# A change to a kernel

A Trainium2 kernel in Tile. Each change is traced through the code before it is run; then its result is given, and at the end why.

## The inputs

From the reference program:

~~~python
D_MODEL = 1024
BATCH = 1
SEQ = 512
DEPTH = 1
RET_HEADS = 4
RET_DK = 128
RET_DV = 256
RET_CHUNK = 128
ROPE_BASE = 10000.0
MOBA_HEADS = 8
MOBA_DH = 64
MOBA_BLOCK = 256
MOBA_TOPK = 3
MOBA_QBLOCK = 64
FFN_HIDDEN = ((8 * D_MODEL + 3 * 256 - 1) // (3 * 256)) * 256
RET_QK = RET_HEADS * RET_DK
RET_V = RET_HEADS * RET_DV
MOBA_W = MOBA_HEADS * MOBA_DH
IN_SPLITS = (RET_QK, RET_QK, RET_V, RET_V, MOBA_W, MOBA_W, MOBA_W, D_MODEL, D_MODEL)
IN_COLS = sum(IN_SPLITS)
RMS_EPS = 1e-6
GN_EPS = 1e-5
NEG = -1e30
kernel_name = "hybrid_retention_moba_block"
_drawn_inputs = setup_inputs
def setup_inputs(seed: int = 0) -> dict:
    key = jax.random.key(seed)
    ks = jax.random.split(key, 12)
    def w(k, shape, fan_in):
        return jax.random.normal(k, shape, jnp.float32) * fan_in ** -0.5
    def gain(k, shape):
        return 1.0 + 0.02 * jax.random.normal(k, shape, jnp.float32)
    return {
        "x": jax.random.normal(ks[0], (BATCH, SEQ, D_MODEL), jnp.float32),
        "norm1_w": gain(ks[1], (DEPTH, D_MODEL)),
        "w_in": w(ks[2], (DEPTH, D_MODEL, IN_COLS), D_MODEL),
        "q_norm_w": gain(ks[3], (DEPTH, MOBA_DH)),
        "k_norm_w": gain(ks[4], (DEPTH, MOBA_DH)),
        "w_ret_out": w(ks[5], (DEPTH, RET_V, D_MODEL), RET_V),
        "w_moba_out": w(ks[6], (DEPTH, MOBA_W, D_MODEL), MOBA_W),
        "w_o": w(ks[7], (DEPTH, D_MODEL, D_MODEL), D_MODEL),
        "norm2_w": gain(ks[8], (DEPTH, D_MODEL)),
        "w_ffn_gate": w(ks[9], (DEPTH, D_MODEL, FFN_HIDDEN), D_MODEL),
        "w_ffn_up": w(ks[10], (DEPTH, D_MODEL, FFN_HIDDEN), D_MODEL),
        "w_ffn_down": w(ks[11], (DEPTH, FFN_HIDDEN, D_MODEL), FFN_HIDDEN),
    }
def setup_inputs(seed=0):
    import zlib
    import numpy as np
    out = dict(_drawn_inputs(seed))
    spreads = {}
    factors = {'norm1_w': 3.57, 'q_norm_w': 8.0, 'k_norm_w': 8.0, 'norm2_w': 4.235}
    for name, (base, spread) in spreads.items():
        noise = np.random.default_rng([zlib.crc32(name.encode()), seed]).standard_normal(out[name].shape)
        drawn = base * np.exp(spread * noise) if base else spread * noise
        out[name] = __import__('jax').numpy.asarray(drawn.astype(out[name].dtype))
    for name, factor in factors.items():
        out[name] = (out[name] * factor).astype(out[name].dtype)
    return out
~~~

## The kernel

This version passes the check below.

~~~python
from contextlib import ExitStack
import numpy as np
import concourse.bass as bass
import concourse.tile as tile
from concourse import mybir
from concourse._compat import with_exitstack
F32 = mybir.dt.float32
F32R = mybir.dt.float32r
BF = mybir.dt.bfloat16
AF = mybir.ActivationFunctionType
ALU = mybir.AluOpType
AX = mybir.AxisListType
P = 128
S = 512
D = 1024
KT = D // P
NT = S // P
RH = 4
RDK = 128
RDV = 256
MH = 8
MDH = 64
FH = 2816
FT = FH // P
RMS_EPS = 1e-6
GN_EPS = 1e-5
NEG = -1e30
C_RQ, C_RK, C_RV, C_RG, C_MQ, C_MK, C_MV, C_GA, C_GB = np.cumsum(
    [0, 512, 512, 1024, 1024, 512, 512, 512, 1024]).tolist()
PAIRS = 47
SINGLES = 5
AHEAD = (3, 4)
FAHEAD = (4, 6)
STARTERS = 2
EXTRA = 0
ORDER = (("rg", 0), ("rk", 0), ("rv", 0), ("gb", 0), ("rk", 1), ("rv", 1), ("rg", 1), ("gb", 1), ("b", 0), ("b", 1), ("ga", 0), ("a", 0), ("ga", 1), ("a", 1))
WRQ = (0, 0)
RLAG = (1, 2, 3)
SLAG = (1, 1, 1)
ROT = 1
LATE = 1
RNORM = 4
QKS = 4
RGATE = (2, 0)
SUMS = 2
ATT = (3, 5)
NLAG = 1
OAHEAD = (4, 6)
SLACK = 1000
MARGIN = 0
LLAG = 1
CHUNKS = (6, 8, 8)
LEADS = {6: 4, 8: 3}
K_ID, K_ONE, K_NEG, K_TRI, K_GM, K_GN, K_COS, K_SIN = 0, 128, 256, 384, 512, 528, 544, 1056
K_ALL = 1568
V_N1, V_N2, V_Q, V_K = 0, 8, 16, 17
V_ALL = 18
def weight_plan():
    units = []
    def feat(blocks):
        assert len(blocks) % 16 == 0
        for i in range(0, len(blocks), 16):
            units.append(("F", blocks[i:i + 16]))
    def group(name, col, kts):
        return [(name, k * P, col) for k in range(kts)]
    def wino(name1, col1, name2, col2):
        quarters = ((name1, col1, 0), (name2, col2, 0), (name2, col2, 4), (name1, col1, 4))
        units.append(("W", [(n, (k0 + k) * P, c + i * P) for n, c, k0 in quarters for i in (0, 1) for k in range(4)]))
    units += [("M", (C_MQ, 0)), ("M", (C_MQ, 4)), ("M", (C_MK, 0)), ("M", (C_MK, 4)), ("X", C_MV)]
    for name, i in ORDER:
        if name == "rg":
            units.append(("X", C_RG + 512 * i))
        elif name == "rv":
            units.append(("X", C_RV + 512 * i))
        elif name == "rk" and WRQ[i]:
            wino("w_in", C_RQ + 256 * i, "w_in", C_RK + 256 * i)
        elif name == "rk":
            feat(sum([group("w_in", c + (2 * i + h) * P, KT) for h in (0, 1) for c in (C_RQ, C_RK)], []))
        elif name == "a":
            feat(sum([group("w_ret_out", (4 * i + ct) * P, KT) for ct in range(4)], []))
        elif name == "b":
            feat(sum([group("w_moba_out", (4 * i + ct) * P, 4) for ct in range(4)], []))
        else:
            c = {"ga": C_GA, "gb": C_GB}[name] + 512 * i
            wino("w_in", c + 256, "w_in", c)
    feat(sum([group("w_o", ct * P, KT) for ct in range(KT)], []))
    for c in range(len(CHUNKS)):
        for f in chunk_tiles(c)[::2]:
            wino("w_ffn_gate", f * P, "w_ffn_up", f * P)
        feat([("w_ffn_down", f * P, ct * P) for ct, f in down_order(c) if ct is not None])
    return units
def chunk_tiles(c):
    return range(sum(CHUNKS[:c]), sum(CHUNKS[:c + 1]))
def down_order(c):
    fs = list(chunk_tiles(c))
    lead = LEADS[len(fs)]
    order = [(0, f) for f in fs[:2]] + [(None, None)] + [(0, f) for f in fs[2:-2]] + [(None, None)]
    order += [(ct, f) for ct in range(1, lead) for f in fs[:-2]]
    order += [(ct, f) for ct in range(lead) for f in fs[-2:]]
    return order + [(ct, f) for ct in range(lead, KT) for f in fs]
WFIRST, WLAST = ("B11", "B21", "T1", "B22", "T2"), ("T3", "T4")
WLOAD = {"B11": 0, "B21": 3, "B22": 2}
WNEXT = {"B11": ("T1", 1), "B22": ("T3", 1), "T2": ("T4", 3), "T1": ("T2", None)}
@with_exitstack
def hybrid_block(ctx: ExitStack, tc: tile.TileContext, wall, xin, cin, out):
    nc = tc.nc
    plan = weight_plan()
    NU = len(plan)
    cp = ctx.enter_context(tc.tile_pool(name="consts", bufs=1))
    sp = ctx.enter_context(tc.tile_pool(name="acts", bufs=SINGLES))
    bp = ctx.enter_context(tc.tile_pool(name="pairs", bufs=PAIRS))
    tp = ctx.enter_context(tc.tile_pool(name="small", bufs=2))
    dp = ctx.enter_context(tc.tile_pool(name="spill", bufs=1, space=bass.MemoryType.DRAM))
    pp = ctx.enter_context(tc.tile_pool(name="psum", bufs=8, space=bass.MemoryType.PSUM))
    ctx.enter_context(tc.manual_schedule())
    def act(name, dt=F32):
        return sp.tile([P, 512], dt, name=name, tag="a")
    def big(name, dt=F32):
        return bp.tile([P, 1024], dt, name=name, tag="b")
    def halves(name, dt=F32):
        t = big(name, dt)
        return t[:, :512], t[:, 512:]
    def small(name, n, bufs=2):
        return tp.tile([P, n], F32, name=name, tag=name, bufs=bufs)
    uid = [0]
    def nm(s):
        uid[0] += 1
        return f"{s}_{uid[0]}"
    def main_ps():
        return pp.tile([P, 512], F32, name=nm("pm"), tag="bank")
    def side_ps():
        return pp.tile([P, 512], F32, name=nm("ps"), tag="bank")
    A = nc.scalar
    load = {"pe": 0.0, "dve": 0.0}
    class Paced:
        def __init__(self, engine, cost):
            self.engine, self.cost = engine, cost
        def __getattr__(self, name):
            f = getattr(self.engine, name)
            def call(out, *args, **kw):
                self.cost(max(x.free_size() for x in (out, *args) if hasattr(x, "free_size")))
                return f(out, *args, **kw)
            return call
    def dve_cost(n):
        load["dve"] += 70 + 1.08 * n
    def pe_cost(n):
        load["pe"] += max(n, 128) * 0.42
    V, T = Paced(nc.vector, dve_cost), Paced(nc.tensor, pe_cost)
    class Piece:
        def __init__(self, high, low, hlag, llag):
            self.high, self.low, self.h, self.l = high, low, None, None
            self.hlag, self.llag, self.age = hlag, hlag + llag, 0
            self.due()
        def due(self):
            if self.h is None and self.age >= self.hlag:
                self.h = self.high()
            if self.l is None and self.age >= self.llag:
                self.l = self.low(self.h)
            return self.l is not None
        def step(self):
            self.age += 1
            return self.due()
        def finish(self):
            while not self.step():
                pass
        def __getitem__(self, idx):
            self.finish()
            return self.h[idx], self.l[idx]
    later_q = []
    def later(n, f):
        later_q.append([n, f])
    def later_step():
        for e in later_q:
            e[0] -= 1
        while any(e[0] <= 0 for e in later_q):
            e = next(e for e in later_q if e[0] <= 0)
            later_q.remove(e)
            e[1]()
    raw, chunk_of = {}, {}
    pieces = {}
    porder, loads = [], []
    chunk, over = 0, []
    for u, (kind, _) in enumerate(plan):
        w = kind in "WX"
        chunk_of[u] = chunk
        loads += [(u, q, chunk + c) for q, c in (WLOAD.items() if w else ((i, i) for i in range(2)))]
        chunk += 4 if w else 2
        if w:
            mine = [(u, q) for q in WFIRST]
            porder += mine[:1] + over[:1] + mine[1:3] + (over[1:] + mine[3:] if over else mine[:2:-1])
            over = [(u, q) for q in WLAST]
        else:
            porder += over + [(u, q) for q in range(2)] * (u >= STARTERS)
            over = []
    wstate = {"next": 0, "live": 0, "cap": AHEAD, "load": 0}
    wwait = []
    def load_w(parts=1):
        if wstate["load"] >= len(loads):
            return []
        u, q, c = loads[wstate["load"]]
        wstate["load"] += 1
        t = raw[u, q] = big(f"raw{u}_{q}")
        n = 1024 // parts
        def part(i):
            s = slice(i * n, (i + 1) * n)
            nc.sync.dma_start(t[:, s], wall[c, :, s])
        return [lambda i=i: part(i) for i in range(parts)]
    def used(r):
        u, q = r
        if q == "B22" and (u, "T2") not in made:
            return
        t = raw.pop(r)
        if q not in WNEXT:
            for f in load_w():
                f()
            return
        q, c = WNEXT[q]
        if c is None:
            V.tensor_tensor(t, t, raw[u, "B22"], ALU.add)
            made.add((u, q))
            if (u, "B22") in split_w:
                used((u, "B22"))
        else:
            nc.gpsimd.dma_start(t, wall[chunk_of[u] + c], accum_op=ALU.add)
        raw[u, q] = t
    made, split_w = set(), set()
    def piece_emit():
        u, q = r = porder[wstate["next"]]
        wstate["next"] += 1
        wstate["live"] += 1
        src = raw[r]
        def high():
            h = big(f"wh{u}_{q}", F32R)
            A.copy(h, src)
            return h
        def low(h):
            l = big(f"wl{u}_{q}", F32R)
            V.tensor_tensor(l, src, h.bitcast(F32), ALU.subtract)
            split_w.add(r)
            used(r)
            return l
        p = Piece(high, low, 0, LLAG)
        pieces[u, q] = p
        wwait.append(p)
    def ready(u, q):
        return (u, q) in raw and (q != "T1" or (u, "B22") in raw)
    def advance(n):
        later_step()
        for p in list(wwait):
            if p.step():
                wwait.remove(p)
        load["dve"] = max(load["dve"], load["pe"] - SLACK)
        for _ in range(n):
            if wstate["next"] < len(porder) and ready(*porder[wstate["next"]]) and (
                    wstate["live"] < wstate["cap"][0] or (
                    wstate["live"] < wstate["cap"][1] and load["dve"] < load["pe"] - MARGIN)):
                piece_emit()
    def piece(u, q):
        while (u, q) not in pieces:
            for p in list(wwait):
                if p.step():
                    wwait.remove(p)
            if ready(*porder[wstate["next"]]):
                piece_emit()
        return pieces[u, q]
    def piece_done(u, q):
        wstate["live"] -= 1
        del pieces[u, q]
    def blk(u, i, n=1):
        q, j = divmod(i, 8)
        return piece(u, q)[:, j * P:(j + n) * P]
    def mm3(ps, st, mv, start, stop, skip=False):
        (sh, sl), (mh, ml) = st, mv
        T.matmul(ps, lhsT=sh, rhs=mh, start=start, stop=False, skip_group_check=skip)
        T.matmul(ps, lhsT=sh, rhs=ml, start=False, stop=False, skip_group_check=skip)
        T.matmul(ps, lhsT=sl, rhs=mh, start=False, stop=stop, skip_group_check=skip)
    waiting = []
    def settle():
        for p in list(waiting):
            if p.step():
                waiting.remove(p)
    def split(name, src, scale=None, lag=0):
        lows = []
        def high():
            h, l = halves(name, F32R)
            lows.append(l)
            if scale is None:
                A.copy(h, src)
            else:
                A.activation(h, src, AF.Copy, scale=scale)
            return h
        def low(h):
            l = lows[0]
            if scale is None:
                V.tensor_tensor(l, src, h.bitcast(F32), ALU.subtract)
            else:
                V.scalar_tensor_tensor(l, src, scale, h.bitcast(F32), ALU.mult, ALU.subtract)
            return l
        p = Piece(high, low, lag, SLAG[2])
        waiting.append(p)
        return p
    def rsqrt(name, v, n, bufs=2):
        s = small(name + "_s", n)
        y = small(name + "_y", n, bufs)
        t = small(name + "_t", n)
        A.activation(s, v, AF.Sqrt)
        V.reciprocal(y, s)
        V.tensor_tensor(t, y, y, ALU.mult)
        V.tensor_tensor(t, t, v, ALU.mult)
        V.tensor_scalar(t, t, -0.5, 1.5, ALU.mult, ALU.add)
        V.tensor_tensor(y, y, t, ALU.mult)
        return y
    warm = cp.tile([P, 1], F32, name="warm")
    V.memset(warm, 1.0)
    A.activation(warm, warm, AF.Sqrt)
    vec = cp.tile([P, V_ALL], F32, name="vec")
    cst = cp.tile([P, K_COS], F32, name="cst")
    xv, xt, first = big("xv"), {}, []
    xt[0] = xv[:, V_ALL:V_ALL + S]
    for k in range(0, KT, 2):
        xt[k + 1], xt[k + 2] = halves(f"x{k}")
        first += load_w(2)
    nc.sync.dma_start(xv[:, :V_ALL + S], xin[:, :V_ALL + S])
    first[0]()
    for k in range(1, KT):
        nc.sync.dma_start(xt[k], xin[:, V_ALL + k * S:V_ALL + (k + 1) * S])
        first[k]()
    nc.sync.dma_start(cst[:, :K_TRI], cin[:, :K_TRI])
    nc.sync.dma_start(cst[:, K_TRI:], cin[:, K_TRI:K_COS])
    cs = big("cs")
    nc.sync.dma_start(cs, cin[:, K_COS:K_ALL])
    cosT, sinT = cs[:, :512], cs[:, 512:]
    ident = cst[:, K_ID:K_ID + P]
    tri = cst[:, K_TRI:K_TRI + P]
    ones = cst[:, K_ONE:K_ONE + P]
    def two(x):
        return x.rearrange("p (u c) -> p u c", u=2)
    class Wino:
        def __init__(self, name):
            self.name, self.m, self.src = name, {}, {}
        def put(self, m, k, src, scale=None):
            if k % 2 == 0:
                self.m[m, k // 2] = halves(f"{self.name}{m}{k}", F32R)
            h, l = (x[:, (k % 2) * 256:(k % 2) * 256 + 256] for x in self.m[m, k // 2])
            if scale is None:
                A.copy(h, src)
            else:
                src, x = src
                A.activation(h, x, AF.Copy, scale=scale)
            return lambda: V.tensor_tensor(l, src, h.bitcast(F32), ALU.subtract)
        def add(self, k, f):
            lo, hi = slice(0, 256), slice(256, 512)
            if k < 4:
                self.src[k] = f
                s = act(nm("ws"))
                V.tensor_tensor(s[:, lo], f[:, lo], f[:, hi], ALU.subtract)
                a = self.put("S3", k, s[:, lo])
                b = self.put("A11", k, f[:, lo])
                a()
                b()
            else:
                k -= 4
                g = self.src.pop(k)
                s, s4 = act(nm("ws")), act(nm("ws"))
                V.tensor_tensor(s[:, lo], f[:, hi], g[:, hi], ALU.subtract)
                a = self.put("S1", k, s[:, lo])
                V.scalar_tensor_tensor(s[:, hi], s[:, lo], -1.0, g[:, lo], ALU.mult, ALU.subtract)
                b = self.put("S2", k, s[:, hi])
                a()
                V.scalar_tensor_tensor(s4[:, lo], s[:, hi], -1.0, f[:, lo], ALU.mult, ALU.subtract)
                a = self.put("A12", k, f[:, lo])
                b()
                b = self.put("S4", k, s4[:, lo])
                a()
                a = self.put("A22", k, f[:, hi])
                b()
                a()
        def sums(self, f):
            lo, hi = ([x[:, :, c:c + 256] for x in f] for c in (0, 256))
            s = {}
            def step(m, j, a, b):
                def go():
                    t = s[m, j] = act(nm("ws"))
                    if isinstance(a, str):
                        V.scalar_tensor_tensor(two(t), two(s[a, j]), -1.0, b, ALU.mult, ALU.subtract)
                    else:
                        V.tensor_tensor(two(t), a, b, ALU.subtract)
                    h, l = self.m[m, j] = halves(f"{self.name}{m}{j}", F32R)
                    A.copy(h, t)
                    return lambda: V.tensor_tensor(l, t, h.bitcast(F32), ALU.subtract)
                return go
            todo = [step("S1", j, hi[j + 2], hi[j]) for j in (0, 1)]
            todo += [step("S2", j, "S1", lo[j]) for j in (0, 1)]
            todo += [step("S4", j, "S2", lo[j + 2]) for j in (0, 1)]
            todo += [step("S3", j, lo[j], hi[j]) for j in (0, 1)]
            return todo
        def __call__(self, m, k):
            c = slice((k % 2) * 256, (k % 2) * 256 + 256)
            return tuple(x[:, c] for x in self.m[m, k // 2])
    hW, mw, hf = Wino("h"), {}, {}
    acc1 = act("acc1")
    for k in range(KT):
        if k % 2 == 0:
            hf[k // 2] = big(f"hf{k}")
        f = two(hf[k // 2])[:, k % 2]
        n1 = xv[:, V_N1 + k:V_N1 + k + 1]
        V.tensor_scalar(f, xt[k], n1, None, ALU.mult)
        c = slice(k % 2 * 512, k % 2 * 512 + 512)
        if k % 2 == 0:
            wh, wl = big(f"mh{k}", F32R), big(f"ml{k}", F32R)
        w = raw[k // 4, k // 2 % 2][:, c]
        m = ("A11", "A21") if k < 4 else ("A12", "A22")
        lows = [hW.put(m[0], k % 4, (f[:, :256], xt[k][:, :256]), n1)]
        A.copy(wh[:, c], w)
        lows.append(hW.put(m[1], k % 4, (f[:, 256:], xt[k][:, 256:]), n1))
        lows[0]()
        V.tensor_tensor(wl[:, c], w, wh[:, c].bitcast(F32), ALU.subtract)
        lows[1]()
        mw[k] = (wh[:, c], wl[:, c])
        if k % 2 == 1:
            used((k // 4, k // 2 % 2))
        if k == 0:
            A.activation(acc1, xt[k], AF.Square)
        else:
            sq = act(nm("sq"))
            A.activation(sq, xt[k], AF.Square)
            V.tensor_tensor(acc1, acc1, sq, ALU.add)
    V.tensor_copy(vec, xv[:, :V_ALL])
    sums = hW.sums([two(hf[j]) for j in range(4)])
    identb = cp.tile([P, P], BF, name="identb")
    negb = cp.tile([P, P], BF, name="negb")
    def row_factor(name, accs):
        ps = side_ps()
        for t in range(NT):
            for i, a in enumerate(accs):
                T.matmul(ps[:, 2 * t:2 * t + 2], lhsT=a[:, t * P:(t + 1) * P], rhs=ones[:, 0:2],
                         start=i == 0, stop=i == len(accs) - 1)
        v = small(name + "_v", NT)
        V.tensor_scalar(v, ps[:, 0:2 * NT].rearrange("p (t c) -> p t c", c=2)[:, :, 0], 1.0 / D, RMS_EPS,
                        ALU.mult, ALU.add)
        return rsqrt(name, v, NT, 1)
    def row_bcast(name, r, then=None):
        dg = []
        def diag():
            for t in range(NT):
                d = tp.tile([P, P], F32, name=nm("dg"), tag="dg", bufs=4)
                V.tensor_scalar(d, ident, st[r][:, t:t + 1], None, ALU.mult)
                dg.append(d)
        def spread():
            ps = side_ps()
            for t in range(NT):
                T.matmul(ps[:, t * P:(t + 1) * P], lhsT=ones, rhs=dg[t], start=True, stop=True)
            st[name] = act(name)
            A.copy(st[name], ps)
            if then:
                then()
        return [diag, None, spread]
    st = {}
    bg = []
    def run_bg(n):
        for _ in range(n):
            if bg:
                f = bg.pop(0)
                if f:
                    f()
            settle()
    cur = [0]
    def tok_double(mov, evac):
        pss = [main_ps() for _ in range(NT)]
        lows = []
        for k in range(KT):
            for t in range(NT):
                m = ("A11", "A21", "A12", "A22")[k // 4 * 2 + t // 2]
                mm3(pss[t], tuple(x[:, t % 2 * P:t % 2 * P + P] for x in hW(m, k % 4)), mov(k), k == 0, k == KT - 1)
            advance(1)
            for l in lows:
                l()
            lows = [sums.pop(0)() for _ in range(SUMS) if sums and k < KT - 1 and cur[0]]
            run_bg(1)
        for t in range(NT):
            evac(t, pss[t])
        cur[0] += 2
    wpend = []
    def feat_blocks(blocks, nbg=1):
        pos = 0
        banks = {}
        for b in blocks:
            if callable(b):
                b()
                continue
            g, moving, first, last, evac = b
            if first:
                banks[g] = main_ps()
            u = cur[0] + pos // 16
            mv = moving()
            if isinstance(mv, list):
                for i, m in enumerate(mv):
                    mm3(banks[g][:, i * 256:(i + 1) * 256], blk(u, pos % 16), m, first and i == 0, last, True)
            else:
                mm3(banks[g], blk(u, pos % 16), mv, first, last)
            pos += 1
            if pos % 4 == 0:
                if pos % 8 == 0:
                    piece_done(u, (pos - 1) % 16 // 8)
                advance(1)
            elif pos % 2 == 0:
                later_step()
            if last:
                evac(banks.pop(g))
            if pos % 4 == 0:
                run_bg(nbg)
        assert pos % 16 == 0
        cur[0] += pos // 16
    def feat_section(groups, nbg=1):
        feat_blocks([(i, lambda k=k, m=m: m(k), k == 0, k == n - 1, e)
                     for i, (n, m, e) in enumerate(groups) for k in range(n)], nbg)
    wpend = []
    def wino_finish():
        if wpend:
            wpend.pop(0)()
    def wino_prod(w, u, bank, m, q, start, stop, out):
        pc = piece(u, q)
        tok = plan[u][0] == "X"
        for i in (0, 1):
            for k in range(4):
                if tok:
                    st, mv = tuple(x[:, i * P:(i + 1) * P] for x in w(m, k)), pc[:, k * 256:(k + 1) * 256]
                else:
                    st, mv = pc[:, (4 * i + k) * P:(4 * i + k + 1) * P], w(m, k)
                mm3(bank[:, i * 256:(i + 1) * 256], st, mv, start and i == k == 0, stop and k == 3, True)
            if i == 1:
                piece_done(u, q)
            advance(1)
            if i == 1:
                later(1, lambda: out(bank))
            run_bg(1)
    def wino_unit(w, ev):
        u = cur[0]
        cur[0] += 1
        X = main_ps()
        wino_prod(w, u, X, "A11", "B11", True, False, ev.p1)
        wino_finish()
        Z = main_ps()
        wino_prod(w, u, Z, "A12", "B21", True, True, ev.c11)
        Y = main_ps()
        wino_prod(w, u, Y, "S1", "T1", True, False, ev.p5)
        def second():
            wino_prod(w, u, Y, "S4", "B22", False, True, ev.c12 if alone else lambda y: None)
        def both(x):
            ev.u2(x)
            if not alone:
                later(1, lambda: ev.c12(Y))
        alone = not wpend
        wino_finish()
        if not alone:
            second()
        wino_prod(w, u, X, "S2", "T2", False, False, both)
        if alone:
            second()
        assert not wpend
        wpend.append(lambda: wino_prod(w, u, X, "S3", "T3", False, False, ev.c22))
        wpend.append(lambda: wino_prod(w, u, X, "A22", "T4", False, True, ev.c21))
    class Quarters:
        def __init__(self, out):
            self.out, self.a, self.b = out, big(nm("qa")), big(nm("qb"))
        def p1(self, x):
            A.copy(self.a[:, :512], x)
        def p5(self, y):
            A.activation(self.a[:, 512:], y, AF.Copy, scale=-1.0)
        def u2(self, x):
            A.activation(self.b[:, :512], x, AF.Copy, scale=-1.0)
        def c11(self, z):
            a = self.a[:, :512]
            V.tensor_tensor(a, z, a, ALU.add)
            later(1, lambda: self.out(0, 0, a))
        def c12(self, y):
            b = self.b[:, :512]
            V.tensor_tensor(b, b, y, ALU.subtract)
            later(1, lambda: self.out(0, 1, b))
        def c22(self, x):
            self.free, b = self.a[:, 512:], self.b[:, 512:]
            V.tensor_tensor(b, self.free, x, ALU.subtract)
            later(1, lambda: self.out(1, 1, b))
        def c21(self, x):
            self.out(1, 0, x)
    mqT, mkT = {}, {}
    r1 = {}
    ss = cp.tile([P, 2, NT, MH], F32, name="ss")
    qraw, kraw = {}, {}
    def qk_evac(i, tiles):
        def f(t, ps):
            if t % 2 == 0:
                tiles[t], tiles[t + 1] = halves(nm("qk"))
            sq = act(nm("sqh"))
            A.copy(tiles[t], ps)
            A.activation(sq, ps, AF.Square)
            V.tensor_reduce(ss[:, i, t, :], sq.rearrange("p (h d) -> p h d", d=MDH), AX.X, ALU.add)
        return f
    def qk_scales():
        n = 2 * NT * MH
        v = small("ssv", n, 1)
        v4 = v.rearrange("p (a t h) -> p a t h", a=2, t=NT)
        V.tensor_tensor(v4, ss, st["r1sq"].unsqueeze(1).unsqueeze(3).to_broadcast([P, 2, NT, MH]), ALU.mult)
        V.tensor_scalar(v, v, 1.0 / MDH, RMS_EPS, ALU.mult, ALU.add)
        y = rsqrt("ssr", v, n, 1)
        y4 = y.rearrange("p (a t h) -> p a t h", a=2, t=NT)
        V.tensor_tensor(y4, y4, st["r1"].unsqueeze(1).unsqueeze(3).to_broadcast([P, 2, NT, MH]), ALU.mult)
        V.tensor_scalar(st["qs"], y[:, :NT * MH], MDH ** -0.5, None, ALU.mult)
        st["ks"] = y4[:, 1]
    def k_norm(t):
        rw = kraw[t].rearrange("p (h d) -> p h d", d=MDH)
        V.tensor_tensor(rw, rw, st["ks"][:, t, :].unsqueeze(2).to_broadcast([P, MH, MDH]), ALU.mult)
    def q_transpose(g):
        ps = side_ps()
        for t in range(NT):
            T.transpose(ps[:, t * P:(t + 1) * P], qraw[t][:, g * P:(g + 1) * P], ident)
        mqT[g] = split(f"mq{g}", ps, None, SLAG[0])
    def split_heads(name, src, scale, lag):
        H, L = big(name + "h", F32R), big(name + "l", F32R)
        own = [(slice(r * MDH, (r + 1) * MDH), slice(r * 512, (r + 1) * 512)) for r in (0, 1)]
        for x in (H, L):
            for p, c in own:
                nc.gpsimd.memset(x[p, 512 - c.start:1024 - c.start].bitcast(F32), 0.0)
        def high():
            for p, c in own:
                A.activation(H[p, c], src[p], AF.Copy, scale=scale[p])
            return H
        def low(h):
            for p, c in own:
                V.scalar_tensor_tensor(L[p, c], src[p], scale[p], H[p, c].bitcast(F32), ALU.mult, ALU.subtract)
            return L
        p = Piece(high, low, lag, SLAG[2])
        waiting.append(p)
        return p
    def k_transpose(g):
        ps = side_ps()
        for t in range(NT):
            T.transpose(ps[:, t * P:(t + 1) * P], kraw[t][:, g * P:(g + 1) * P], ident)
        mkT[g] = split_heads(f"mk{g}", ps, st["wqk"], SLAG[0])
    st["qs"] = cp.tile([P, NT * MH], F32, name="qs")
    def norm1_rows():
        V.tensor_copy(identb, ident)
        V.tensor_copy(negb, cst[:, K_NEG:K_NEG + P])
        st["r1"] = row_factor("r1", [acc1])
        st["r1sq"] = small("r1sq", NT, 1)
        V.tensor_tensor(st["r1sq"], st["r1"], st["r1"], ALU.mult)
        st["wqk"] = small("wqk", 1, 1)
        V.tensor_tensor(st["wqk"], vec[:, V_Q:V_Q + 1], vec[:, V_K:V_K + 1], ALU.mult)
    tok_double(lambda k: mw[k], qk_evac(0, qraw))
    bg.append(norm1_rows)
    for g in range(4):
        bg.append(lambda g=g: q_transpose(g))
    bg += row_bcast("r1b", "r1")
    def k_pieces(k):
        u, q = cur[0] + k // 4, k % 4 // 2
        x = piece(u, q)[:, k % 2 * 512:k % 2 * 512 + 512]
        if k % 2 == 1:
            piece_done(u, q)
        return x
    held = {}
    def k_mov(k):
        if k not in held:
            held[k] = k_pieces(k)
        return held[k]
    tok_double(k_mov, qk_evac(1, kraw))
    bg += [None] * QKS + [qk_scales]
    for t in range(NT):
        bg.append(lambda t=t: k_norm(t))
    for g in range(4):
        bg.append(lambda g=g: k_transpose(g))
    mv = {}
    def mv_out(pair, u, x):
        for i in (0, 1):
            t = 2 * pair + i
            if i == 0 and t not in mv:
                mv[t], mv[t + 1] = halves(f"mv{t}")
            A.activation(mv[t][:, u * 256:(u + 1) * 256], x[:, i * 256:(i + 1) * 256], AF.Copy,
                         scale=st["r1"][:, t:t + 1])
        if (pair, u) == (1, 0):
            for n in range(len(items) + ATT[1]):
                bg.append(lambda n=n: att_step(n))
    for _ in range(EXTRA):
        for f in load_w():
            f()
    wino_unit(hW, Quarters(mv_out))
    srg_ev = {}
    items = []
    for g in range(MH // 2):
        items += [(g, (0, 1), 0), None, (g, (0, 1), 1), None] + [(g, (r,), i) for i in (2, 3) for r in (0, 1)]
    att = {}
    def att_scores(g, heads, i):
        W, d, n = (i + 1) * P, slice(i * P, (i + 1) * P), len(heads)
        h = g * 2 + heads[0]
        kh, kl = (two(x)[:, heads[0]:heads[0] + n, :W] for x in mkT[g][:, :])
        ps = side_ps()[:, :n * W].rearrange("p (u c) -> p u c", u=n)
        mm3(ps, mqT[g][:, d], (kh, kl), True, False)
        T.matmul(ps[:, :, d], lhsT=identb, rhs=negb.unsqueeze(1).to_broadcast([P, n, P]), start=False, stop=True)
        mx, nb, l, rl = (small(x, 2, 6) for x in ("mx", "nb", "l", "rl"))
        V.tensor_reduce(mx[:, :n], ps, AX.X, ALU.max)
        q = st["qs"][:, i * MH + h:i * MH + h + n]
        V.scalar_tensor_tensor(nb[:, :n], mx[:, :n], -1.0, q, ALU.mult, ALU.mult)
        p = act(nm("p"))
        for x in range(n):
            A.activation(p[:, x * W:(x + 1) * W], ps[:, x], AF.Exp, bias=nb[:, x:x + 1], scale=q[:, x:x + 1],
                         accum_out=l[:, x:x + 1])
        def norm():
            V.reciprocal(rl[:, :n], l[:, :n])
            for x in range(n):
                o = p[:, x * W:(x + 1) * W]
                V.tensor_scalar(o, o, rl[:, x:x + 1], None, ALU.mult)
        later(NLAG, norm)
        att[g, heads, i] = p
    pT, PT = {}, (0, 512, 0, 256)
    def pt_tile(g, r, j):
        x = pT[g][r if j < 2 else 2]
        return x, PT[j] + (384 * r if j >= 2 else 0)
    def att_transpose(g, heads, i):
        p = att.pop((g, heads, i))
        W = (i + 1) * P
        ps = side_ps()
        for j in range(len(heads) * (i + 1)):
            T.transpose(ps[:, j * P:(j + 1) * P], p[:, j * P:(j + 1) * P], ident)
        if i == 0:
            pT[g] = [big(nm("pt")) for _ in range(3)]
        for x, r in enumerate(heads):
            y, a = ps[:, x * W:(x + 1) * W], pT[g][r]
            if i == 0:
                A.copy(a[:, :P], y)
                continue
            A.copy(a[:, i * P:i * P + 4 * P].rearrange("p (u c) -> p u c", c=P)[:, 0:4:3, :],
                   y[:, :2 * P].rearrange("p (u c) -> p u c", u=2))
            if i >= 2:
                b, o = pt_tile(g, r, 2)
                o += (i - 2) * P
                A.copy(b[:, o:o + W - 2 * P], y[:, 2 * P:])
    def att_values(g):
        ps = side_ps()
        for j in range(NT):
            for r in (0, 1):
                x, o = pt_tile(g, r, j)
                h = 2 * g + r
                T.matmul(ps[r * MDH:(r + 1) * MDH, j * P:], lhsT=mv[j][:, h * MDH:(h + 1) * MDH],
                         rhs=x[:, o:o + S - j * P], start=j == 0, stop=j == NT - 1, skip_group_check=True)
        del pT[g]
        moT[g] = split(f"moT{g}", ps, None, SLAG[0])
    def att_step(n):
        for f, lag in ((att_transpose, ATT[0]), (att_scores, 0)):
            if 0 <= n - lag < len(items) and items[n - lag]:
                f(*items[n - lag])
        m = n - ATT[1]
        if 0 <= m < len(items) and items[m] and items[m][1:] == ((1,), NT - 1):
            att_values(items[m][0])
    moT = {}
    srg = {}
    def rg_unit(n):
        def out(pair, i, x):
            if (pair, i) == (1, 0):
                A.copy(ev.free, x)
                x = ev.free
            srg[2 * n + i, pair] = x
            if (pair, i) == (1, 0):
                gates(n)
                ret_done("rg")
        ev = Quarters(out)
        wino_unit(hW, ev)
    ready_gates = []
    def gates(n):
        ready_gates.append(n)
        for m in (0, 1):
            if ready_gates.count(m) == 2:
                ready_gates[:] = [x for x in ready_gates if x != m]
                bg.extend([None] * RGATE[m] + [lambda h=2 * m + i, p=p: ret_gate(h, p) for i in (0, 1) for p in (0, 1)])
    due = ["rg", "rg", "rv", "rv"]
    def ret_done(name):
        due.remove(name)
        if not due:
            later(1, ret_finish)
    rT = {}
    class Two:
        def __init__(self, h, l):
            self.h, self.l = h, l
        def __getitem__(self, idx):
            return self.h[idx], self.l[idx]
    def rot_out(h0):
        def f(r, c, x):
            a, b = halves(nm("rot"))
            hf = RDK // 2
            if h0 is None:
                c, h = c
                V.tensor_tensor(a, x, cosT, ALU.mult)
                V.tensor_tensor(b[:hf], x[hf:], sinT[hf:], ALU.mult)
                V.tensor_tensor(b[hf:], x[:hf], sinT[:hf], ALU.mult)
                V.tensor_tensor(a, a, b, ALU.add)
                (rqT, rkT)[c][h] = split(f"r{c}_{h}", a, None, SLAG[1])
                return
            cos, sin = (y[:, r * 256:(r + 1) * 256].unsqueeze(1).to_broadcast([P, 2, 256]) for y in (cosT, sinT))
            V.tensor_tensor(two(a), two(x), cos, ALU.mult)
            V.tensor_tensor(two(b)[:hf], two(x)[hf:], sin[hf:], ALU.mult)
            V.tensor_tensor(two(b)[hf:], two(x)[:hf], sin[:hf], ALU.mult)
            V.tensor_tensor(a, a, b, ALU.add)
            if (c, h0) not in rT:
                H, L = big(f"rH{c}_{h0}", F32R), big(f"rL{c}_{h0}", F32R)
                rT[c, h0] = H, L
                for i in (0, 1):
                    s = slice(i * 512, (i + 1) * 512)
                    (rqT, rkT)[c][h0 + i] = Two(H[:, s], L[:, s])
            H, L = (two(y)[:, :, r * 256:(r + 1) * 256] for y in rT[c, h0])
            later(ROT, lambda: A.copy(H, two(a)))
            later(ROT + 1, lambda: V.tensor_tensor(L, two(a), H.bitcast(F32), ALU.subtract))
        return f
    rqT, rkT = {}, {}
    rv = {}
    def rv_out(h0):
        def f(pair, i, x):
            rv[h0 + i, pair] = split(f"rv{h0 + i}_{pair}", x, None, 0 if (pair, i) == (1, 0) else SLAG[1])
            if (pair, i) == (1, 0):
                a, b = ([lambda h=h, j=j: ret_scores(h, j) for j in range(NT)] for h in (h0, h0 + 1))
                v, w = ([lambda h=h, p=p: ret_values(h, p) for p in range(2)] for h in (h0, h0 + 1))
                bg.extend(a + b[:2] + [None, None] + v + b[2:] + [None] * 4 + w + [None])
                gates(h0 // 2)
                ret_done("rv")
        return f
    sk = small("sk", RH * NT, 1)
    V.tensor_tensor(sk.rearrange("p (h t) -> p h t", t=NT),
                    cst[:, K_GM:K_GM + 16].rearrange("p (h t) -> p h t", t=NT),
                    st["r1sq"].unsqueeze(1).to_broadcast([P, RH, NT]), ALU.mult)
    gq = small("gq", RH * NT, 1)
    V.tensor_tensor(gq.rearrange("p (h t) -> p h t", t=NT),
                    cst[:, K_GN:K_GN + 16].rearrange("p (h t) -> p h t", t=NT),
                    st["r1"].unsqueeze(1).to_broadcast([P, RH, NT]), ALU.mult)
    gq2 = small("gq2", RH * NT, 1)
    V.tensor_tensor(gq2, gq, gq, ALU.mult)
    sc, ro = {}, {}
    mvs = cp.tile([P, RH * NT, 2], F32, name="mvs")
    sc_off = {0: ("a", 0), 1: ("b", 0), 2: ("c", 0), 3: ("b", 384)}
    def ret_scores(h, j):
        n0 = min(j * P, 256)
        w = S - n0
        ps = side_ps()
        mm3(ps[:, :w], rkT[h][:, j * P:(j + 1) * P], rqT[h][:, n0:], True, True)
        key, off = sc_off[j]
        if off == 0:
            sc[h, key] = halves(nm("sc"), F32R)
        H, L = sc[h, key]
        d0 = j * P - n0
        s = sk[:, h * NT + j:h * NT + j + 1]
        tmp = tp.tile([P, P], F32, name=nm("dia"), tag="dg", bufs=4)
        rest = S - (j + 1) * P
        o, d = slice(off + P, off + P + rest), slice(off, off + P)
        def first():
            V.scalar_tensor_tensor(tmp, ps[:, d0:d0 + P], s, tri, ALU.mult, ALU.mult)
            if rest:
                A.activation(H[:, o], ps[:, d0 + P:w], AF.Copy, scale=s)
        def second():
            A.copy(H[:, d], tmp)
            if rest:
                V.scalar_tensor_tensor(L[:, o], ps[:, d0 + P:w], s, H[:, o].bitcast(F32), ALU.mult, ALU.subtract)
        later(RLAG[0], first)
        later(RLAG[1], second)
        later(RLAG[2], lambda: V.tensor_tensor(L[:, d], tmp, H[:, d].bitcast(F32), ALU.subtract))
    def ret_values(h, pair):
        ps = side_ps()
        for i in (2 * pair, 2 * pair + 1):
            c = (i % 2) * 256
            for j in range(i + 1):
                key, off = sc_off[j]
                o = off + (i - j) * P
                mm3(ps[:, c:c + 256], tuple(x[:, o:o + P] for x in sc[h, key]),
                    rv[h, j // 2][:, (j % 2) * 256:(j % 2) * 256 + 256], j == 0, j == i)
        def stats():
            for i in (0, 1):
                bs = tp.tile([P, 6], F32, name=nm("bs"), tag="bs", bufs=4)
                V.bn_stats(bs, ps[:, i * 256:(i + 1) * 256])
                V.bn_aggr(mvs[:, h * NT + 2 * pair + i, :], bs)
            if pair == 0:
                ro[h, 0], ro[h, 1] = halves(f"ro{h}")
            A.copy(ro[h, pair], ps)
        later(1, stats)
    def ret_stats():
        v = small("gnv", RH * NT, 1)
        V.tensor_tensor(v, mvs[:, :, 1], gq2, ALU.mult)
        V.tensor_scalar(v, v, GN_EPS, None, ALU.add)
        y = rsqrt("gn", v, RH * NT, 1)
        V.tensor_tensor(y, y, gq, ALU.mult)
        st["gn"] = y
        st["gb"] = b = small("gb", RH * NT, 1)
        V.scalar_tensor_tensor(b, mvs[:, :, 0], -1.0, y, ALU.mult, ALU.mult)
    def ret_gate(h, pair):
        x = srg[h, pair]
        sg = act(nm("sg"))
        for i in (0, 1):
            t = 2 * pair + i
            c = slice(i * 256, (i + 1) * 256)
            A.activation(sg[:, c], x[:, c], AF.Sigmoid, scale=st["r1"][:, t:t + 1])
        def gate():
            for i in (0, 1):
                t = 2 * pair + i
                c = slice(i * 256, (i + 1) * 256)
                V.scalar_tensor_tensor(x[:, c], x[:, c], st["r1"][:, t:t + 1], sg[:, c], ALU.mult, ALU.mult)
        later(1, gate)
    def ret_norm(h, pair):
        o = ro[h, pair]
        for i in (0, 1):
            c = slice(i * 256, (i + 1) * 256)
            x = h * NT + 2 * pair + i
            A.activation(o[:, c], o[:, c], AF.Identity, scale=st["gn"][:, x:x + 1], bias=st["gb"][:, x:x + 1])
        later(1, lambda: V.tensor_tensor(o, o, srg[h, pair], ALU.mult))
    retT = {}
    def ret_transpose(f):
        h, half = divmod(f, 2)
        ps = side_ps()
        for t in range(NT):
            c = (t % 2) * 256 + half * P
            T.transpose(ps[:, t * P:(t + 1) * P], ro[h, t // 2][:, c:c + P], ident)
        retT[f] = split(f"ret{f}", ps, None, SLAG[0])
    def ret_finish():
        bg.append(ret_stats)
        bg.append(None)
        order = [(h, x) for h in range(RH) for x in range(2)]
        for n in range(len(order) + RNORM):
            if n < len(order):
                bg.append(lambda n=n: ret_norm(*order[n]))
            if n >= RNORM:
                bg.append(lambda f=n - RNORM: ret_transpose(f))
    def hmov(k):
        m = ("A11", "A21") if k < 4 else ("A12", "A22")
        return [hW(x, k % 4) for x in m]
    def rk_unit(n):
        h = 2 * n
        if WRQ[n]:
            wino_unit(hW, Quarters(rot_out(h)))
        else:
            blocks = [((c, x), lambda k=k: hmov(k), k == 0, k == KT - 1,
                       lambda ps, c=c, x=x: later(1, lambda: rot_out(None)(0, (c, x), ps)))
                      for x in (h, h + 1) for c in (0, 1) for k in range(KT)]
            feat_blocks(blocks[:2] + [wino_finish] + blocks[2:8] + [wino_finish] + blocks[8:])
    def rv_unit(n):
        wino_unit(hW, Quarters(rv_out(2 * n)))
    sga, sgb, mixT = {}, {}, {}
    def tokens(row, i):
        return row[:, i * 256:(i + 1) * 256].unsqueeze(1).to_broadcast([P, 2, 256])
    def gate_out(dst, ct0):
        tiles = {}
        def f(r, c, x):
            if c not in tiles:
                tiles[c] = big(nm("g"))
                ct = ct0 + 2 * (1 - c)
                for i in (0, 1):
                    dst[ct + i] = tiles[c][:, i * 512:(i + 1) * 512]
            g = two(tiles[c])[:, :, r * 256:(r + 1) * 256]
            V.tensor_tensor(g, two(x), tokens(st["r1b"], r), ALU.mult)
            later(1, lambda: A.activation(g, g, AF.Sigmoid))
        return f
    def b_evac(ct):
        def f(ps):
            V.tensor_tensor(sgb[ct], ps, sgb[ct], ALU.mult)
        return f
    def a_evac(ct):
        def f(ps):
            m = sga.pop(ct)
            V.tensor_tensor(m, ps, m, ALU.mult)
            V.tensor_tensor(m, m, sgb.pop(ct), ALU.add)
            mixT[ct] = split(f"mix{ct}", m, None, SLAG[1])
        return f
    def branch(cts, n, mov, evac):
        blocks = [(ct, lambda k=k: mov[k][:, :], k == 0, k == n - 1, evac(ct)) for ct in cts for k in range(n)]
        feat_blocks(blocks[:2] + [wino_finish] + blocks[2:8] + [wino_finish] + blocks[8:])
    make = {
        "rg": rg_unit, "rk": rk_unit, "rv": rv_unit,
        "ga": lambda n: wino_unit(hW, Quarters(gate_out(sga, 4 * n))),
        "gb": lambda n: wino_unit(hW, Quarters(gate_out(sgb, 4 * n))),
        "a": lambda n: branch(range(4 * n, 4 * n + 4), KT, retT, a_evac),
        "b": lambda n: branch(range(4 * n, 4 * n + 4), 4, moT, b_evac),
    }
    for name, n in ORDER:
        make[name](n)
    assert not bg
    x2 = {}
    x2d = dp.tile([P, KT, S], F32, name="x2d")
    acc2, hfs = [], {}
    h2 = Wino("h2")
    for k in range(KT):
        if k % 2 == 0:
            x2[k], x2[k + 1] = halves(f"xr{k}")
        nc.gpsimd.dma_start(x2[k], xin[:, V_ALL + k * S:V_ALL + (k + 1) * S])
    def o_evac(ct):
        def f(ps):
            V.tensor_tensor(x2[ct], ps, x2[ct], ALU.add)
            if ct % 2 == 0:
                hfs[ct], hfs[ct + 1] = halves(f"h2f{ct}")
            hf = hfs.pop(ct)
            V.tensor_scalar(hf, x2[ct], vec[:, V_N2 + ct:V_N2 + ct + 1], None, ALU.mult)
            h2.add(ct, hf)
            sq = act(nm("sq"))
            A.activation(sq, x2[ct], AF.Square)
            if 0 < ct < KT - LATE:
                nc.gpsimd.dma_start(acc2[0], sq, accum_op=ALU.add)
            else:
                acc2.append(sq)
            nc.sync.dma_start(x2d[:, ct, :], x2.pop(ct))
        return f
    wstate["cap"] = OAHEAD
    feat_section([(KT, lambda k: mixT[k][:, :], o_evac(ct)) for ct in range(KT)])
    gT = {}
    def norm2_a():
        st["r2"] = row_factor("r2", acc2)
    unscaled = []
    def scaled(f):
        if "r2b" in st:
            f()
        else:
            unscaled.append(f)
    def scale_now():
        for f in unscaled:
            f()
    class Hidden:
        def __init__(self, f):
            self.f = f
            self.a, self.b = big(nm("fa")), big(nm("fb"))
        def p1(self, x):
            A.copy(self.a[:, :512], x)
        def p5(self, y):
            A.activation(self.a[:, 512:], y, AF.Copy, scale=-1.0)
        def u2(self, x):
            A.activation(self.b[:, :512], x, AF.Copy, scale=-1.0)
        def c11(self, z):
            a = self.a[:, :512]
            V.tensor_tensor(a, z, a, ALU.add)
            scaled(self.gate)
        def gate(self):
            a = self.a[:, :512]
            V.tensor_tensor(two(a), two(a), tokens(st["r2b"], 0), ALU.mult)
            later(1, lambda: A.activation(a, a, AF.Silu))
        def c12(self, y):
            b = self.b[:, :512]
            V.tensor_tensor(b, b, y, ALU.subtract)
        def c22(self, x):
            V.tensor_tensor(self.b[:, 512:], self.a[:, 512:], x, ALU.subtract)
        def c21(self, x):
            scaled(lambda: self.gate2(x))
        def gate2(self, x):
            a = self.a[:, 512:]
            V.tensor_tensor(two(a), two(x), tokens(st["r2b"], 1), ALU.mult)
            later(1, lambda: A.activation(a, a, AF.Silu))
            if self.f in chunk_tiles(len(CHUNKS) - 1):
                b = self.b.rearrange("p (h u c) -> p h u c", h=2, u=2)
                V.tensor_tensor(b, b, two(st["r2b"]).unsqueeze(2).to_broadcast([P, 2, 2, 256]), ALU.mult)
            later(2, lambda: V.tensor_tensor(self.b, self.b, self.a, ALU.mult))
            later(3, self.done)
        def done(self):
            h, l = big(f"gh{self.f}", F32R), big(f"gl{self.f}", F32R)
            src = self.b.rearrange("p (h u c) -> p u h c", h=2, u=2)
            hv, lv = (x.rearrange("p (u h c) -> p u h c", h=2, u=2) for x in (h, l))
            A.copy(hv, src)
            for i in (0, 1):
                gT[self.f + i] = tuple(x[:, i * 512:(i + 1) * 512] for x in (h, l))
            later(1, lambda: V.tensor_tensor(lv, src, hv.bitcast(F32), ALU.subtract))
    def hidden(f):
        while f not in gT:
            later_step()
        return gT[f]
    acc = {}
    def down(c, ct):
        def e(ps):
            if c == 0:
                if ct % 2 == 0:
                    acc[ct], acc[ct + 1] = halves(f"acc{ct}")
                A.copy(acc[ct], ps)
                return
            a = acc[ct]
            if c < len(CHUNKS) - 1:
                V.tensor_tensor(a, ps, a, ALU.add)
            if c == len(CHUNKS) - 2:
                V.tensor_tensor(a, a, st["r2b"], ALU.mult)
                nc.gpsimd.dma_start(a, x2d[:, ct, :], accum_op=ALU.add)
            if c == len(CHUNKS) - 1:
                o = act(nm("o"))
                n = 1 if ct < KT - 1 else 2
                for t in (slice(i * S // n, (i + 1) * S // n) for i in range(n)):
                    V.tensor_tensor(o[:, t], ps[:, t], a[:, t], ALU.add)
                    nc.sync.dma_start(out[:, ct, t], o[:, t])
        return e
    wstate["cap"] = FAHEAD
    bg += [None] * 4 + [norm2_a, None, None] + row_bcast("r2b", "r2", scale_now)
    for c in range(len(CHUNKS)):
        for f in chunk_tiles(c)[::2]:
            wino_unit(h2, Hidden(f))
        fs = list(chunk_tiles(c))
        feat_blocks([wino_finish if ct is None else
                     (ct, lambda f=f: hidden(f), f == fs[0], f == fs[-1], down(c, ct))
                     for ct, f in down_order(c)])
    assert cur[0] == NU
def _consts():
    c = np.zeros((P, K_ALL), np.float32)
    p = np.arange(P)
    c[:, K_ID:K_ID + P] = np.eye(P)
    half = RDK // 2
    inv = (10000.0 ** (-np.arange(half) / half)).astype(np.float32)
    ang = (np.arange(S, dtype=np.float32)[None, :] * inv[:, None]).astype(np.float64)
    c[:half, K_COS:K_COS + S] = c[half:, K_COS:K_COS + S] = np.cos(ang)
    c[:half, K_SIN:K_SIN + S] = np.sin(ang)
    c[half:, K_SIN:K_SIN + S] = -np.sin(ang)
    c[:, K_TRI:K_TRI + P] = p[None, :] >= p[:, None]
    c[:, K_NEG:K_NEG + P] = np.where(p[None, :] > p[:, None], NEG, 0.0)
    c[:, K_ONE:K_ONE + P] = 1.0
    for h in range(RH):
        lg = np.log1p(-2.0 ** (-5.0 - h))
        for t in range(NT):
            c[:, K_GM + h * NT + t] = np.exp(-(t * P + p) * lg) * RDK ** -0.5
            c[:, K_GN + h * NT + t] = np.exp((t * P + p) * lg)
    return c
def kernel(**inputs):
    import concourse.bacc as bacc
    from concourse.bass_utils import run_bass_kernel_spmd
    w = {n: np.asarray(inputs[n])[0] for n in
         ("w_in", "w_ret_out", "w_moba_out", "w_o", "w_ffn_gate", "w_ffn_up", "w_ffn_down")}
    plan = weight_plan()
    rows = []
    for kind, what in plan:
        if kind == "M":
            c, k = what
            rows += [w["w_in"][r * P:(r + 2) * P, c:c + 512].reshape(2, P, 512).transpose(1, 0, 2)
                     for r in (k, k + 2)]
        elif kind == "X":
            rows += [w["w_in"][r * P:(r + 4) * P, c:c + 256].reshape(4, P, 256).transpose(1, 0, 2)
                     for r, c in ((0, what), (0, what + 256), (4, what + 256), (4, what))]
        else:
            rows += [np.concatenate([w[name][r:r + P, c:c + P] for name, r, c in what[i:i + 8]], axis=1)
                     for i in range(0, len(what), 8)]
    wall = np.stack([r.reshape(P, 1024) for r in rows])
    x = np.asarray(inputs["x"])[0]
    xin = np.empty((P, V_ALL + KT * S), np.float32)
    xin[:, V_ALL:] = x.T.reshape(KT, P, S).transpose(1, 0, 2).reshape(P, KT * S)
    xin[:, V_N1:V_N1 + 8] = np.asarray(inputs["norm1_w"])[0].reshape(KT, P).T
    xin[:, V_N2:V_N2 + 8] = np.asarray(inputs["norm2_w"])[0].reshape(KT, P).T
    xin[:, V_Q] = np.tile(np.asarray(inputs["q_norm_w"])[0], 2)
    xin[:, V_K] = np.tile(np.asarray(inputs["k_norm_w"])[0], 2)
    arrays = {"wall": wall, "xin": xin, "cin": _consts()}
    nc = bacc.Bacc("TRN2", target_bir_lowering=False, num_devices=1)
    args = [nc.dram_tensor(n, a.shape, F32, kind="ExternalInput").ap() for n, a in arrays.items()]
    args.append(nc.dram_tensor("out", (P, KT, S), F32, kind="ExternalOutput").ap())
    with tile.TileContext(nc) as tc:
        hybrid_block(tc, *args)
    r = run_bass_kernel_spmd(nc, [arrays], core_ids=[0])
    o = np.asarray(r.results[0]["out"]).reshape(P, KT, S)
    return np.ascontiguousarray(o.transpose(2, 1, 0).reshape(1, S, D))
~~~

## The check

Each version is built for the chip and then run in the instruction-level simulator with its race detector on. The run must end, and the outputs must be finite and agree with the reference within bounds. A version can fail by a data race, a semaphore race, a deadlock, NaN or inf, wrong values, a read of memory that it has not written, or a refusal by the build. The simulator fills memory that was never written with NaN and refuses most reads of bytes that still belong to an earlier tile. Tile gives a tile its slot at its first write; tiles of one tag take their slots in the order in which the code first writes them, while other ready work may be reordered; a deadlock over slots is found when the kernel is built. The race detector takes semaphore waits and drains, with what follows from them, as order. Queue order serves between TensorE's matmuls and transposes, except in the row-tile case below; on another engine it does not order a compute instruction's write after an earlier compute instruction's read, whatever the distance. It also counts as data races, when nothing orders them, two engines on one PSUM bank and 32-partition quadrant, reads included; two matmuls from different row tiles of one tiling mode into one bank and quadrant; and two Pool instructions in which different Q7 cores both read or both write the same 16 partitions, the cores being counted from each operand's start partition. A wait on an engine's compute instruction covers its earlier compute instructions. Most reads of SBUF or PSUM bytes last written under another tensor's name are refused, padding included.

## Change 1, to the kernel above

~~~diff
--- before.py
+++ after.py
@@ -33,6 +33,7 @@
 FAHEAD = (4, 6)
 STARTERS = 2
 EXTRA = 0
+FEXTRA = 2
 ORDER = (("rg", 0), ("rk", 0), ("rv", 0), ("gb", 0), ("rk", 1), ("rv", 1), ("rg", 1), ("gb", 1), ("b", 0), ("b", 1), ("ga", 0), ("a", 0), ("ga", 1), ("a", 1))
 WRQ = (0, 0)
 RLAG = (1, 2, 3)
@@ -1081,6 +1082,9 @@
                     nc.sync.dma_start(out[:, ct, t], o[:, t])
         return e
     wstate["cap"] = FAHEAD
+    for _ in range(FEXTRA):
+        for f in load_w():
+            f()
     bg += [None] * 4 + [norm2_a, None, None] + row_bcast("r2b", "r2", scale_now)
     for c in range(len(CHUNKS)):
         for f in chunk_tiles(c)[::2]:
~~~

### Trace

1. Hunk 1 adds the Python constant `FEXTRA = 2`. Hunk 2, placed after `wstate["cap"] = FAHEAD`, calls `load_w()` twice and runs its one part each. It touches `wstate["load"]`, two new `raw{u}_{q}` tiles of tag "b" (47 slots of [P, 1024] F32), the sync DMA queue and reads of `wall`. No PSUM or new shape is touched.

2. Legality of the new call. `load_w(parts=1)` gives n = 1024 and one lambda writing `t[:, 0:1024]` from `wall[c, :, 0:1024]`. That is the ordinary whole-tile load made by `used`. If the list were exhausted, `return []` makes the inner loop empty. The tiles go under the keys of `loads`, in order, and each key is written before `ready` lets a piece read it.

3. How long does the addition last? At the start, k = 0, 2, 4, 6 load four raw tiles. `used` replaces a tile only when it retires: "B21" retires at once, B11 becomes T1, T2, T4 in the same tile, and B22 becomes T3. So the raw count stays at 4 before the hunk and 6 after it, until the loads run out. It is a lasting +2, and slots are the main question.

4. When is a slot shortage fatal? Tag "b" takes slots in code order. A first write waiting on readers already emitted is only a wait. It becomes a cycle if more than 47 tiles are live at one code point and the last readers still to be emitted wait for that write or for work behind it. So live counts are needed.

5. At the hunk itself: `mixT`, `x2`, the `h2f` tiles and hW have had their last accesses emitted by `feat_section`. `h2` holds A11, A12, A22 and S1 to S4, 7 names times 2 = 14. Raw 6. Pieces: OAHEAD's cap of 6 times two tiles = 12. Sum 32 of 47.

6. Chunk 0 (three units): h2 14, raw 6, pieces 12, gh/gl at most 6, plus Hidden a/b. `norm2_a` and the `row_bcast` steps are ten background entries. Each product runs two, so r2b exists around the end of the first unit's five products, and few Hidden tiles are held. 32 + 6 + 4 = 42. The `acc` tiles (4) come in pairs during down. By then the Hidden tiles have drained to the last unit's, so 46 is a generous bound.

7. Chunks 1 and 2 (four units each): h2 14 and acc 4 give 18. Middle point, unit 4 running: gh/gl of units 1 and 2 = 4. Unit 3 finishes inside unit 4: `gate2`, then the product at +2 releases a, `done` at +3 writes one tile, and the low at +4 writes the second and releases b. Crudely, 4 + 2 + 4 Hidden = 10. Total 18 + 10 + 6 + 12 = 46. In down, unit 4's `done` gives 8 + 2 = 10 at worst, again 46. Both are within 47, and a is really released before `done`, so 45 is nearer.

8. Can pieces exceed the cap of 6? `piece` emits without testing the cap, but only when the needed piece is missing. `porder` for a unit with `over` is B11, T3, B21, T1, T4, B22, T2. `wino_unit` consumes B11, T3, B21, T1, T4, B22, T2, the same order. Without `over` the order is B11, B21, T1, T2, B22, which matches the `alone` path. For F units T3 and T4 come first in `porder`, while the first two blocks use (u, 0): three live at most are needed. Forcing at a full cap does not arise. A piece whose low is not yet made holds one tile fewer.

9. Do earlier loads change readiness badly? `ready` for T1 asks for `(u, "B22") in raw`; loads run B11, B21, B22, so more lookahead makes it true sooner. `used` for B22 still waits for T2 in `made`. The accumulating DMA `nc.gpsimd.dma_start(t, ..., accum_op=ALU.add)` rewrites a tile whose readers are emitted before it. Tile derives those dependencies from the accesses. The load and the accumulate touch the same named tile, so a semaphore wait stands between them.

10. The "a" tag (5 slots) and banks: piece emission uses neither. Earlier emission shifts the copies and subtracts, and what `used` emits behind them, between other instructions. The pacing value alters counts of emission, not operands or arithmetic.

11. Weighing. The riskiest access is the two extra raw writes at peak, bounded by 46 of 47 through the cap test in `advance` and the retire-one, load-one rule in `used`. No race, uninitialised read or value change follows. Forecast: the version should pass, with a residual slot deadlock risk if the peak is undercounted.

Verdict before the run: it passes the check (chance of passing: 85 in 100).

### Result

The version passed the check. It also gave the right result on a Trainium2 chip.

## Why change 1 passed

A near version deadlocked:

~~~text
DeadlockException: Deadlock detected!
Tile qb_140_1984 (needed by I-2407, InstActivation from kernel.py::571) is waiting for a slot of tag 'b' of pool 'pairs' (bufs=47); all of that tag's slots are held by cs_106, g_163_2237, hA110_113, hA112_138, hA120_165, hA122_192, hA210_116, hA212_141, hA220_168, hA222_195, hS10_374, hS11_378, hS20_420, hS21_424, hS30_485, hS31_489, hS40_453, hS41_457, moT0_1493, moT1_1812, moT2_2090, moT3_2316, qa_139_1983, qa_52_800, qb_53_801, r0_0_1315, r0_1_1593, r1_0_1491, r1_1_1683, raw10_1_2001, raw11_0_2147, raw11_1_2302, raw12_B11_2332, raw12_B21_2359, rv0_0_1851, rv0_1_2298, rv1_0_2049, rv1_1_2197, [cut]
[cut]
~~~

From that version to this one:

~~~diff
--- before.py
+++ after.py
@@ -33,5 +33,6 @@
 FAHEAD = (4, 6)
 STARTERS = 2
-EXTRA = 1
+EXTRA = 0
+FEXTRA = 2
 ORDER = (("rg", 0), ("rk", 0), ("rv", 0), ("gb", 0), ("rk", 1), ("rv", 1), ("rg", 1), ("gb", 1), ("b", 0), ("b", 1), ("ga", 0), ("a", 0), ("ga", 1), ("a", 1))
 WRQ = (0, 0)
@@ -1082,4 +1083,7 @@
         return e
     wstate["cap"] = FAHEAD
+    for _ in range(FEXTRA):
+        for f in load_w():
+            f()
     bg += [None] * 4 + [norm2_a, None, None] + row_bcast("r2b", "r2", scale_now)
     for c in range(len(CHUNKS)):
~~~

The place most likely to break is tag `"b"` of pool `pairs`, with 47 slots. Each additional `load_w()` raises the number of raw tiles until the loads run out, because `used` starts a new load each time a tile retires.

The near version had `EXTRA = 1`. Its extra load ran before `wino_unit(hW, Quarters(mv_out))`, so the lookahead stood through the attention and retention phase. The message, whose list is cut, names among the holders 16 `hW` tiles (`hA110` to `hS41`), `cs_106`, `g_163`, four `moT`, four `r0`/`r1` and four `rv` splits, three `qa`/`qb` tiles and five raw tiles. `qb_140` found no slot. All 47 slots were held by tiles with accesses still to come later in code, and none could come free before that write, so Tile reports a deadlock.

The change sets `EXTRA = 0` and adds its two loads after `wstate["cap"] = FAHEAD`. There `hW`, `moT`, `rqT`, `rkT`, `rv`, `ro`, `srg` and `mixT` have had their last accesses emitted, and `h2` holds 14 tiles. The deciding rule, from the message and the code, is that a tag's live tiles must not exceed its `bufs` when a new one needs a slot and their last accesses wait behind that new tile's write. The pass shows that the later placement fits. The exact peak there is not printed.

The trace in hindsight. Step 5 decided it: the hunk stands after the crowded phase, with `h2` at 14 tiles and 6 raw.

Step 8 holds. With `wpend` filled, `wino_unit` consumes B11, T3, B21, T1, T4, B22, T2, and on the `alone` path B11, B21, T1, T2, B22, which `mine[:2:-1]` gives in `porder` too.

Step 6 counts rightly: the background entries are 4 + 3 + 3 = 10, and each product runs two. 

The slot sums in steps 6 and 7 were estimates; the pass settles the fit.

To carry over. When a change adds prefetch tiles that replace themselves as they retire, count the tag's live tiles in every phase after the point of insertion, since the same addition can deadlock before a crowded phase and fit after it.
